# Reordered SSD convolution blocks with early group-0 diagonal work, and the slot, weight-load and y-staging changes that go with it

A Trainium2 kernel in Tile, reviewed for correctness before it was run.

## The reference

~~~python
import math
import jax, jax.numpy as jnp
from jax import lax
import numpy as np
D_MODEL = 1024
BATCH = 1
SEQ = 512
DEPTH = 2
GRID_W = 64
CTX_LEN = 256
HEAD_DIM = 64
MIX_WIDTH = D_MODEL
NA_WIDTH = MIX_WIDTH // 4
NA_HEADS = NA_WIDTH // HEAD_DIM
NA_WIN_ROWS = 8
NA_WIN_COLS = 16
SSD_WIDTH = MIX_WIDTH // 2
SSD_HEADDIM = 64
SSD_HEADS = SSD_WIDTH // SSD_HEADDIM
SSD_GROUPS = 2
SSD_HEADS_PER_GROUP = SSD_HEADS // SSD_GROUPS
SSD_STATE = 128
SSD_CONV = 5
SSD_CHUNK = 128
SSD_CONV_CH = SSD_WIDTH + 2 * SSD_GROUPS * SSD_STATE
GQA_WIDTH = MIX_WIDTH - NA_WIDTH - SSD_WIDTH
GQA_Q_HEADS = GQA_WIDTH // HEAD_DIM
GQA_KV_HEADS = GQA_Q_HEADS // 2
GQA_REP = GQA_Q_HEADS // GQA_KV_HEADS
Q_BLOCK = 128
ROPE_THETA = 10000.0
ROPE_PAIRS = HEAD_DIM // 4
NA_IN = 3 * NA_WIDTH
SSD_IN = SSD_WIDTH + SSD_CONV_CH + 2 * SSD_HEADS
GQA_IN = GQA_WIDTH + 2 * GQA_KV_HEADS * HEAD_DIM
IN_WIDTH = NA_IN + SSD_IN + GQA_IN
FFN_HIDDEN = -(-(8 * D_MODEL) // (3 * 256)) * 256
EPS = 1e-6
kernel_name = 'hybrid_na_ssd_gqa_dit_block'
def rms_norm(x, w):
    xf = x.astype(jnp.float32)
    y = xf * lax.rsqrt(jnp.mean(xf * xf, axis=-1, keepdims=True) + EPS)
    return y.astype(x.dtype) * w
def axial_rope(x, rows, cols):
    freqs = ROPE_THETA ** (-jnp.arange(ROPE_PAIRS, dtype=jnp.float32) / ROPE_PAIRS)
    def rotate(xh, pos):
        ang = pos[:, None] * freqs[None, :]
        ang = jnp.concatenate([ang, ang], axis=-1)[None, :, None, :]
        cos = jnp.cos(ang).astype(xh.dtype)
        sin = jnp.sin(ang).astype(xh.dtype)
        x1, x2 = jnp.split(xh, 2, axis=-1)
        return xh * cos + jnp.concatenate([-x2, x1], axis=-1) * sin
    half = HEAD_DIM // 2
    return jnp.concatenate([rotate(x[..., :half], rows), rotate(x[..., half:], cols)], axis=-1)
def gqa_softmax_attention(q, k, v):
    s = jnp.einsum('bqgrd,bkgd->bgrqk', q, k) * (HEAD_DIM ** -0.5)
    p = jax.nn.softmax(s.astype(jnp.float32), axis=-1).astype(v.dtype)
    return jnp.einsum('bgrqk,bkgd->bqgrd', p, v)
def neighbourhood_attention(u, u_c, rpb, ctx_out):
    b, l, _ = u.shape
    lc = u_c.shape[1]
    rows = l // GRID_W
    wh = min(NA_WIN_ROWS, rows)
    q, k, v = [t.reshape(b, rows, GRID_W, NA_HEADS, HEAD_DIM) for t in jnp.split(u, 3, axis=-1)]
    qc, kc, vc = [t.reshape(b, lc, NA_HEADS, HEAD_DIM) for t in jnp.split(u_c, 3, axis=-1)]
    scale = HEAD_DIM ** -0.5
    r = jnp.arange(rows)
    col = jnp.arange(GRID_W)
    r_start = jnp.clip(r - wh // 2, 0, rows - wh)
    rows_idx = r_start[:, None] + jnp.arange(wh)[None, :]
    c_start = jnp.clip(col - NA_WIN_COLS // 2, 0, GRID_W - NA_WIN_COLS)
    in_win = (col[None, :] >= c_start[:, None]) & (col[None, :] < c_start[:, None] + NA_WIN_COLS)
    dr = rows_idx - r[:, None] + NA_WIN_ROWS - 1
    dc = jnp.clip(col[None, :] - col[:, None] + NA_WIN_COLS - 1, 0, 2 * NA_WIN_COLS - 2)
    bias = rpb[:, dr[:, None, :, None], dc[None, :, None, :]].transpose(1, 0, 2, 3, 4)
    kb = k[:, rows_idx]
    vb = v[:, rows_idx]
    s_win = jnp.einsum('brqhd,brswhd->brhqsw', q, kb) * scale + bias[None]
    s_win = jnp.where(in_win[:, None, :], s_win, -jnp.inf)
    s_ctx = jnp.einsum('brqhd,bkhd->brhqk', q, kc) * scale
    n_win = wh * GRID_W
    s = jnp.concatenate([s_win.reshape(b, rows, NA_HEADS, GRID_W, n_win), s_ctx], axis=-1)
    p = jax.nn.softmax(s.astype(jnp.float32), axis=-1).astype(v.dtype)
    p_win = p[..., :n_win].reshape(b, rows, NA_HEADS, GRID_W, wh, GRID_W)
    p_ctx = p[..., n_win:]
    y = jnp.einsum('brhqsw,brswhd->brqhd', p_win, vb) + jnp.einsum('brhqk,bkhd->brqhd', p_ctx, vc)
    y = y.reshape(b, l, NA_WIDTH)
    y_c = None
    if ctx_out:
        y_c = gqa_softmax_attention(qc[:, :, :, None, :], kc, vc).reshape(b, lc, NA_WIDTH)
    return y, y_c
def depthwise_conv(x, w, bias):
    y = lax.conv_general_dilated(x, w[:, None, :], window_strides=(1,),
                                 padding=[(SSD_CONV // 2, SSD_CONV // 2)],
                                 dimension_numbers=('NWC', 'WIO', 'NWC'),
                                 feature_group_count=x.shape[-1])
    return y + bias
def ssd_scan(xs, dt, a, bm, cm, h0):
    b, l, h, p = xs.shape
    n = bm.shape[-1]
    nc = l // SSD_CHUNK
    xr = (xs * dt[..., None]).reshape(b, nc, SSD_CHUNK, h, p)
    br = bm.reshape(b, nc, SSD_CHUNK, h, n)
    cr = cm.reshape(b, nc, SSD_CHUNK, h, n)
    a_cum = jnp.cumsum((dt * a).reshape(b, nc, SSD_CHUNK, h), axis=2)
    seg = a_cum[:, :, :, None, :] - a_cum[:, :, None, :, :]
    causal = jnp.tril(jnp.ones((SSD_CHUNK, SSD_CHUNK), dtype=bool))[None, None, :, :, None]
    decay = jnp.exp(jnp.where(causal, seg, -jnp.inf))
    g = jnp.einsum('bcthn,bcshn->bctsh', cr, br) * decay
    y_diag = jnp.einsum('bctsh,bcshp->bcthp', g, xr)
    to_end = jnp.exp(a_cum[:, :, -1:, :] - a_cum)
    chunk_states = jnp.einsum('bcsh,bcshn,bcshp->bchpn', to_end, br, xr)
    chunk_decay = jnp.exp(a_cum[:, :, -1, :])
    def step(h_prev, inp):
        dec, st = inp
        return dec[:, :, None, None] * h_prev + st, h_prev
    h_final, h_enter = lax.scan(step, h0, (chunk_decay.transpose(1, 0, 2),
                                           chunk_states.transpose(1, 0, 2, 3, 4)))
    h_enter = h_enter.transpose(1, 0, 2, 3, 4)
    y_off = jnp.einsum('bcthn,bcth,bchpn->bcthp', cr, jnp.exp(a_cum), h_enter)
    return (y_diag + y_off).reshape(b, l, h, p), h_final
def ssd_mixer(u, u_c, conv_w, conv_b, dt_bias, a_log, d_skip, norm_w, ctx_out):
    f32 = jnp.float32
    a = -jnp.exp(a_log.astype(f32))
    def prep(v):
        b, l, _ = v.shape
        z, xbc, dt_raw = jnp.split(v, [SSD_WIDTH, SSD_WIDTH + SSD_CONV_CH], axis=-1)
        xbc = jax.nn.silu(depthwise_conv(xbc, conv_w, conv_b))
        xs, bm, cm = jnp.split(xbc, [SSD_WIDTH, SSD_WIDTH + SSD_GROUPS * SSD_STATE], axis=-1)
        xs = xs.reshape(b, l, SSD_HEADS, SSD_HEADDIM).astype(f32)
        bm = jnp.repeat(bm.reshape(b, l, SSD_GROUPS, SSD_STATE), SSD_HEADS_PER_GROUP, axis=2).astype(f32)
        cm = jnp.repeat(cm.reshape(b, l, SSD_GROUPS, SSD_STATE), SSD_HEADS_PER_GROUP, axis=2).astype(f32)
        dt = jax.nn.softplus(dt_raw.reshape(b, l, 2, SSD_HEADS).astype(f32) + dt_bias.astype(f32))
        return z, xs, bm, cm, dt
    def flip(t):
        return jnp.flip(t, axis=1)
    z, xs, bm, cm, dt = prep(u)
    zc, xsc, bmc, cmc, dtc = prep(u_c)
    h0 = jnp.zeros((u.shape[0], SSD_HEADS, SSD_HEADDIM, SSD_STATE), f32)
    yc_f, hc_f = ssd_scan(xsc, dtc[:, :, 0], a[0], bmc, cmc, h0)
    yc_b, hc_b = ssd_scan(flip(xsc), flip(dtc[:, :, 1]), a[1], flip(bmc), flip(cmc), h0)
    y_f, _ = ssd_scan(xs, dt[:, :, 0], a[0], bm, cm, hc_f)
    y_b, _ = ssd_scan(flip(xs), flip(dt[:, :, 1]), a[1], flip(bm), flip(cm), hc_b)
    def finish(yf, yb_flipped, xsd, zz):
        y = yf + flip(yb_flipped) + d_skip.astype(f32)[:, None] * xsd
        y = y.reshape(zz.shape).astype(zz.dtype) * jax.nn.silu(zz)
        return rms_norm(y, norm_w)
    y = finish(y_f, y_b, xs, z)
    y_c = finish(yc_f, yc_b, xsc, zc) if ctx_out else None
    return y, y_c
def gqa_attention(u, u_c, q_norm_w, k_norm_w, ctx_out):
    b, l, _ = u.shape
    lc = u_c.shape[1]
    kv_w = GQA_KV_HEADS * HEAD_DIM
    def prep(v, n):
        q, k, vv = jnp.split(v, [GQA_WIDTH, GQA_WIDTH + kv_w], axis=-1)
        q = rms_norm(q.reshape(b, n, GQA_Q_HEADS, HEAD_DIM), q_norm_w)
        k = rms_norm(k.reshape(b, n, GQA_KV_HEADS, HEAD_DIM), k_norm_w)
        return q, k, vv.reshape(b, n, GQA_KV_HEADS, HEAD_DIM)
    q, k, v = prep(u, l)
    qc, kc, vc = prep(u_c, lc)
    t = jnp.arange(l)
    rows = (t // GRID_W).astype(jnp.float32)
    cols = (t % GRID_W).astype(jnp.float32)
    q = axial_rope(q, rows, cols)
    k = axial_rope(k, rows, cols)
    k_all = jnp.concatenate([k, kc], axis=1)
    v_all = jnp.concatenate([v, vc], axis=1)
    nb = l // Q_BLOCK
    qb = q.reshape(b, nb, Q_BLOCK, GQA_KV_HEADS, GQA_REP, HEAD_DIM).transpose(1, 0, 2, 3, 4, 5)
    o = lax.map(lambda qi: gqa_softmax_attention(qi, k_all, v_all), qb)
    y = o.transpose(1, 0, 2, 3, 4, 5).reshape(b, l, GQA_WIDTH)
    y_c = None
    if ctx_out:
        qcg = qc.reshape(b, lc, GQA_KV_HEADS, GQA_REP, HEAD_DIM)
        y_c = gqa_softmax_attention(qcg, kc, vc).reshape(b, lc, GQA_WIDTH)
    return y, y_c
def swiglu(h, w_gate, w_up, w_down):
    return (jax.nn.silu(h @ w_gate) * (h @ w_up)) @ w_down
def setup_inputs(seed: int = 0) -> dict:
    key = jax.random.key(seed)
    ks = jax.random.split(key, 26)
    f32 = jnp.float32
    L = DEPTH
    def nrm(k, shape, scale):
        return jax.random.normal(k, shape, f32) * scale
    dt0 = jnp.exp(jax.random.uniform(ks[12], (L, 2, SSD_HEADS), f32, math.log(1e-3), math.log(1e-1)))
    return {
        'x': nrm(ks[0], (BATCH, SEQ, D_MODEL), 1.0),
        'c': nrm(ks[1], (BATCH, D_MODEL), 1.0),
        'ctx': nrm(ks[2], (BATCH, CTX_LEN, D_MODEL), 1.0),
        'c_ctx': nrm(ks[3], (D_MODEL,), 1.0),
        'mod_w': nrm(ks[4], (L, D_MODEL, 6 * D_MODEL), 0.5 * D_MODEL ** -0.5),
        'mod_b': nrm(ks[5], (L, 6 * D_MODEL), 0.01),
        'norm_attn_w': 1.0 + nrm(ks[6], (L, D_MODEL), 0.05),
        'norm_ffn_w': 1.0 + nrm(ks[7], (L, D_MODEL), 0.05),
        'w_in': nrm(ks[8], (L, D_MODEL, IN_WIDTH), D_MODEL ** -0.5),
        'na_rpb': nrm(ks[9], (L, NA_HEADS, 2 * NA_WIN_ROWS - 1, 2 * NA_WIN_COLS - 1), 0.1),
        'ssd_conv_w': nrm(ks[10], (L, SSD_CONV, SSD_CONV_CH), SSD_CONV ** -0.5),
        'ssd_conv_b': nrm(ks[11], (L, SSD_CONV_CH), 0.01),
        'ssd_dt_bias': dt0 + jnp.log(-jnp.expm1(-dt0)),
        'ssd_a_log': jnp.log(jax.random.uniform(ks[13], (L, 2, SSD_HEADS), f32, 1.0, 16.0)),
        'ssd_d': 1.0 + nrm(ks[14], (L, SSD_HEADS), 0.05),
        'ssd_norm_w': 1.0 + nrm(ks[15], (L, SSD_WIDTH), 0.05),
        'q_norm_w': 1.0 + nrm(ks[16], (L, HEAD_DIM), 0.05),
        'k_norm_w': 1.0 + nrm(ks[17], (L, HEAD_DIM), 0.05),
        'w_out': nrm(ks[18], (L, MIX_WIDTH, D_MODEL), MIX_WIDTH ** -0.5),
        'ffn_w_gate': nrm(ks[19], (L, D_MODEL, FFN_HIDDEN), D_MODEL ** -0.5),
        'ffn_w_up': nrm(ks[20], (L, D_MODEL, FFN_HIDDEN), D_MODEL ** -0.5),
        'ffn_w_down': nrm(ks[21], (L, FFN_HIDDEN, D_MODEL), FFN_HIDDEN ** -0.5),
        'final_norm_w': 1.0 + nrm(ks[22], (D_MODEL,), 0.05),
    }
def reference(x, c, ctx, c_ctx, mod_w, mod_b, norm_attn_w, norm_ffn_w, w_in, na_rpb,
              ssd_conv_w, ssd_conv_b, ssd_dt_bias, ssd_a_log, ssd_d, ssd_norm_w,
              q_norm_w, k_norm_w, w_out, ffn_w_gate, ffn_w_up, ffn_w_down, final_norm_w):
    cx = ctx
    splits = [NA_IN, NA_IN + SSD_IN]
    for i in range(DEPTH):
        ctx_out = i < DEPTH - 1
        mod = (jax.nn.silu(c) @ mod_w[i] + mod_b[i])[:, None, :]
        mod_c = (jax.nn.silu(c_ctx) @ mod_w[i] + mod_b[i])[None, None, :]
        sh_m, sc_m, g_m, sh_f, sc_f, g_f = jnp.split(mod, 6, axis=-1)
        csh_m, csc_m, cg_m, csh_f, csc_f, cg_f = jnp.split(mod_c, 6, axis=-1)
        h = rms_norm(x, norm_attn_w[i]) * (1.0 + sc_m) + sh_m
        hc = rms_norm(cx, norm_attn_w[i]) * (1.0 + csc_m) + csh_m
        ua, ub, ug = jnp.split(h @ w_in[i], splits, axis=-1)
        uca, ucb, ucg = jnp.split(hc @ w_in[i], splits, axis=-1)
        ya, yca = neighbourhood_attention(ua, uca, na_rpb[i], ctx_out)
        yb, ycb = ssd_mixer(ub, ucb, ssd_conv_w[i], ssd_conv_b[i], ssd_dt_bias[i], ssd_a_log[i],
                            ssd_d[i], ssd_norm_w[i], ctx_out)
        yg, ycg = gqa_attention(ug, ucg, q_norm_w[i], k_norm_w[i], ctx_out)
        x = x + g_m * (jnp.concatenate([ya, yb, yg], axis=-1) @ w_out[i])
        hf = rms_norm(x, norm_ffn_w[i]) * (1.0 + sc_f) + sh_f
        x = x + g_f * swiglu(hf, ffn_w_gate[i], ffn_w_up[i], ffn_w_down[i])
        if ctx_out:
            cx = cx + cg_m * (jnp.concatenate([yca, ycb, ycg], axis=-1) @ w_out[i])
            hcf = rms_norm(cx, norm_ffn_w[i]) * (1.0 + csc_f) + csh_f
            cx = cx + cg_f * swiglu(hcf, ffn_w_gate[i], ffn_w_up[i], ffn_w_down[i])
    return rms_norm(x, final_norm_w)
_drawn_inputs = setup_inputs
def setup_inputs(seed=0):
    import zlib
    import numpy as np
    out = dict(_drawn_inputs(seed))
    spreads = {}
    factors = {'mod_b': 3.386,
     'na_rpb': 35.344,
     'ssd_conv_b': 8.0,
     'ssd_d': 5.556,
     'ssd_norm_w': 3.674,
     'q_norm_w': 8.0,
     'k_norm_w': 8.0,
     'norm_ffn_w': 2.699}
    for name, (base, spread) in spreads.items():
        noise = np.random.default_rng([zlib.crc32(name.encode()), seed]).standard_normal(out[name].shape)
        drawn = base * np.exp(spread * noise) if base else spread * noise
        out[name] = __import__('jax').numpy.asarray(drawn.astype(out[name].dtype))
    for name, factor in factors.items():
        out[name] = (out[name] * factor).astype(out[name].dtype)
    return out
~~~

## The kernel before

This version passed the check below.

Parts that the change does not touch are left out, as marked.

~~~python
import math
from contextlib import ExitStack
import concourse.bass as bass
import concourse.tile as tile
from concourse import mybir
from concourse._compat import with_exitstack
F32 = mybir.dt.float32
F32R = mybir.dt.float32r
AF = mybir.ActivationFunctionType
ALU = mybir.AluOpType
AX = mybir.AxisListType
P = 128
D = 1024
KB = 8
NX = 512
NC = 256
NT = NX + NC
NHID = 22
EPS = 1e-6
L = 2
WK = [1, 0, 6, 7, 2, 3, 4, 5]
UCFG = [(0, 42, 0.5, 44, 22, 46, 47, 48), (0, 28, 0.5, 30, 0, 31, 32, 33)]
@with_exitstack
def hybrid_kernel(ctx: ExitStack, tc: tile.TileContext, a, out, dbg=None):
    nc = tc.nc
    dbg = dbg or {}
    cst = ctx.enter_context(tc.tile_pool(name="cst", bufs=1))
    sb = ctx.enter_context(tc.tile_pool(name="sb", bufs=1))
    ps = ctx.enter_context(tc.tile_pool(name="ps", bufs=1, space=bass.MemoryType.PSUM))
    dr = ctx.enter_context(tc.tile_pool(name="dr", bufs=1, space=bass.MemoryType.DRAM))
    uid = [0]
    def nm(s):
        uid[0] += 1
        return f"{s}_{uid[0]}"
    def T(pool, tag, bufs, shape, dt=F32):
        return pool.tile(shape, dt, tag=tag, bufs=bufs, name=nm(tag))
    XT = ["KA", "KA", "KB", "KB", "QN", "QN", "QN", "QN"]
    HT = ["HY"] * 4 + ["HS"] * 4 + ["HZ"] * 4 + ["PHA"] * 2 + ["PHB"] * 2
    GT = ["GV"] * 2 + ["GX"] * 4 + ["GB"] * 2 + ["GT"] * 2 + ["GC"] * 2 + ["GK", "GR", "GR", "GR"]
    BUFS = {t: (XT + HT + GT).count(t) for t in XT + HT + GT}
    BUFS.update(XFB=2, YO=1, HD=1)
    def slot(tag, dt=F32, shape=(P, NT)):
        return T(sb, tag, BUFS[tag], list(shape), dt)
    def ma(shape=(P, 776), dt=F32):
        return T(sb, "MA", 2, list(shape), dt)
    def mb(shape=(P, 776), dt=F32):
# ... lines 47 to 49 left out
    def sa(shape=(P, 256), dt=F32):
        return T(sb, "SA", 2, list(shape), dt)
    def sb_(shape=(P, 256), dt=F32):
        return T(sb, "SB", 2, list(shape), dt)
    def tiny(n):
        if n <= 16:
            return T(sb, "tiny", 14, [P, n])
        return T(sb, "tiny36", 5, [P, n]) if n <= 36 else T(sb, "tiny96", 4, [P, n])
    def ps_s():
        return T(ps, "S", 2, [P, 1024])
    def ps_t():
        return T(ps, "PT", 2, [P, 512])
    def ps_sm():
# ... lines 63 to 80 left out
    WB = {"wr": 2, "wh": 3, "wl": 3, "vh": 2, "vl": 2}
    V = nc.vector
    S = nc.scalar
    G = nc.gpsimd
    PE = nc.tensor
    POW = G
    c0 = cst.tile([P, 146], F32, name="c0", tag="c0")
# ... lines 88 to 91 left out
    ones = cst.tile([P, P], F32, name="ones", tag="ones")
    V.memset(ones, 1.0)
    mhalf = cst.tile([P, 36], F32, name="mhalf", tag="mhalf")
    V.memset(mhalf, -0.5)
    def load_consts():
        ncol = a["cpk1"].shape[1]
        c1 = cst.tile([P, ncol], F32, name="c1", tag="c1")
        nc.scalar.dma_start(c1, a["cpk1"])
        nrow = a["crow"].shape[1]
        c2 = cst.tile([P, nrow], F32, name="c2", tag="c2")
        nc.scalar.dma_start(c2, a["crow"].to_broadcast([P, nrow]))
        pos = [0, 0]
        def take(i, n):
# ... lines 105 to 114 left out
        r["sinT"] = take(0, 256)
        for k, n in (("dtb", 16), ("alog", 16), ("dsk", 8), ("qnw", 64), ("knw", 64)):
            r[k] = [take(1, n) for _ in range(L)]
        for l in range(L):
            V.tensor_scalar_mul(r["convw"][l], r["convw"][l], 0.5)
            V.tensor_scalar_mul(r["convb"][l], r["convb"][l], 0.5)
            V.tensor_scalar_mul(r["qnw"][l], r["qnw"][l], 0.125)
            S.activation(r["alog"][l], r["alog"][l], AF.Exp)
            V.tensor_scalar_mul(r["alog"][l], r["alog"][l], -1.0)
        return r
    cs = cst.tile([P, KB, 32], F32, name="cs", tag="cs")
    V.memset(cs, 0.0)
    sg0 = tiny(16)
    S.activation(sg0, cv, AF.Silu)
    V.tensor_copy(cs[:, :, 0:2], sg0.rearrange("p (k v) -> p k v", v=2))
    modT = [[None] * 12 for _ in range(L)]
    def mod_loads(l, c, tags):
        w, k = [], 0
        for tag in tags:
            if tag in ("wh", "wl"):
                wt, n = T(sb, tag, WB[tag], [P, 2, 512]), 2
            else:
                wt, n = T(sb, tag, BUFS[tag], [P, 1, 512]), 1
            src = a["mod_w"][k * P : (k + n) * P, c * 512 : (c + 1) * 512]
            nc.sync.dma_start(wt, src.rearrange("(k p) n -> p k n", p=P))
            w += [wt[:, i, :] for i in range(n)]
            k += n
        return w
    def mod_products(w, pm, tile, copy):
        for k in range(KB):
            j = k % 4
            PE.matmul(
                pm[32 * j : 32 * j + 32, 0:512], lhsT=cs[:, k, :], rhs=w[k],
                start=(k < 4), stop=(k >= 4), tile_position=(0, 32 * j),
            )
        ms = [tile() for _ in range(2)]
        for hf in range(2):
            copy(ms[hf], pm[:, hf * 256 : hf * 256 + 256])
        return ms
    def mod_sums(l, c, ms, pt):
        for i in range(4):
            o = (i % 2) * P
            PE.matmul(pt[:, 2 * i : 2 * i + 2], lhsT=ms[i // 2][:, o : o + P], rhs=sel, start=True, stop=True)
        m = cst.tile([P, 4, 2], F32, name=f"mod{l}_{c}", tag=f"mod{l}_{c}")
        V.tensor_tensor(
            m, pt[:, 0:8].rearrange("p (s v) -> p s v", v=2),
            mod_b[l][:, 4 * c : 4 * c + 4].unsqueeze(2).to_broadcast([P, 4, 2]), ALU.add,
        )
        modT[l][c] = m
    def mod_chunk(l, c, w):
        pm = ps_s()
        mod_sums(l, c, mod_products(w, pm, sa, V.tensor_copy), pm)
    def mod_steps(l, c):
        w = mod_loads(l, c, XT)
        yield
        ms = mod_products(w, ps_t(), sb_, lambda o, i_: S.activation(o, i_, AF.Copy))
        yield
        mod_sums(l, c, ms, ps_t())
    def mod_rows():
        r = []
        for i, tag in enumerate(("XFB", "XFB", "YO", "HD")):
            t = T(sb, tag, BUFS[tag], [P, 512])
            x = (ma, mb)[i % 2]([P, 512])
            nc.sync.dma_start(x, a["cvec"][:, i * 512 : i * 512 + 512].to_broadcast([P, 512]))
            S.activation(t, x, AF.Tanh, scale=0.5)
            V.scalar_tensor_tensor(t, t, 1.0, x, ALU.add, ALU.mult)
            S.activation(t, t, AF.Copy, scale=0.5)
            r.append(t)
        return r
    def mod_dots(l, c, rows, ptile):
        acc = T(sb, "macc", 2, [P, 16])
        for b in range(4):
            src = a["mod_wT"][l, 4 * c + b]
            w = T(sb, "wr", 2, [P, 1024])
            nc.sync.dma_start(w, src)
            for hf in range(2):
                wv = w[:, hf * 512 : hf * 512 + 512]
# ... lines 192 to 200 left out
        m = cst.tile([P, 4, 2], F32, name=f"mod{l}_{c}", tag=f"mod{l}_{c}")
# ... lines 202 to 209 left out
    def scale_tiles(l, which, nw):
        res = []
        for i in range(2):
            c = which * 2 + i
            t = cst.tile([P, 4, 2], F32, name=f"sc{l}_{c}", tag=f"sc{l}_{c}")
# ... lines 215 to 217 left out
            )
            res.append(t)
        return res
    def rsqrt_small(ssq, n, inv):
        v = tiny(n)
        V.tensor_scalar(out=v, in0=ssq, scalar1=inv, scalar2=EPS, op0=ALU.mult, op1=ALU.add)
        return rsqrt(v, n)
    def rsqrt(v, n):
        return refine(v, rough(v, n), n)
    def rough(v, n):
        y = tiny(n)
        POW.tensor_tensor(out=y, in0=v, in1=mhalf[:, 0:n], op=ALU.pow)
        return y
    def refine(v, y, n):
        t = tiny(n)
        V.scalar_tensor_tensor(t, y, -0.5, y, ALU.mult, ALU.mult)
        V.tensor_tensor(t, t, v, ALU.mult)
        r = tiny(n)
        V.scalar_tensor_tensor(r, t, 1.5, y, ALU.add, ALU.mult)
        return r
    def parts(ntok):
        return [(0, 0, NX)] + ([(1, NX, NT)] if ntok > NX else [])
    def split(hi, lo, src, scale=None):
# ... lines 241 to 258 left out
    def make_h(l, xT, h, pbs, part, shi, sc):
        v, c0, c1 = part
        n = c1 - c0
        for d in range(KB):
# ... lines 263 to 273 left out
            V.scalar_tensor_tensor(lo, t1, sh, hi.bitcast(F32), ALU.add, ALU.subtract)
    def load_w(src, n, to="w"):
        raw = T(sb, "wr", 2, [P, n])
        nc.sync.dma_start(raw, src)
# ... lines 278 to 280 left out
        return hi, lo
    def proj_ws(pt, wh, wl, xh, xl, nk, segs, ks=None):
        order = ks or list(range(nk))
        for k in order:
# ... lines 285 to 294 left out
    def proj_as(pt, ws, n, kper, xh, xl, t):
        for k in range(KB):
# ... lines 297 to 299 left out
            for i, (s, w) in enumerate(((h0, wh), (h0, wl), (l0, wh))):
# ... lines 301 to 303 left out
                )
    def load_half(dst, src, r0, half, n):
        nc.sync.dma_start(dst[64 * half : 64 * half + 64, 0:n].bitcast(F32), src[r0 : r0 + 64, 0:n])
    def prep_q(src, r0, n):
        Q = slot("QN", F32R)
# ... lines 309 to 311 left out
    def prep_k(src, r0):
        r = []
        for i in range(2):
            K = slot("KA" if i == 0 else "KB", F32R)
# ... lines 316 to 320 left out
    def attn(V2, xk, kts, qcols, bias, yout):
# ... lines 322 to 325 left out
        ph, pr, t2, ms = {}, {}, {}, {}
        def scores(qk, j, qi):
            Q, K1, K2 = qk()
            q0 = qcols[qi]
# ... lines 330 to 408 left out
    C = load_consts()
# ... lines 410 to 429 left out
    for l in range(L):
# ... lines 431 to 445 left out
        def spill(pt, n, name, scale, perm):
# ... lines 447 to 460 left out
            for t in (hi, lo):
                d = dr.tile([P, NT], F32, name=nm(name), tag=nm(name))
# ... lines 463 to 471 left out
        for d in range(KB):
            t = dr.tile([P, NT], F32, name=nm("xsp"), tag=f"xsp{l}_{d}")
# ... lines 474 to 511 left out
        ydr = [dr.tile([P, NT], F32, name=nm("ydr"), tag=nm("ydr")) for _ in range(4)]
# ... lines 513 to 523 left out
        def na_sets():
            for b in range(2):
# ... lines 526 to 530 left out
                for half in range(nhalf):
                    yt = []
                    def yout(pv, qi, b=b, half=half, yt=yt):
# ... lines 534 to 536 left out
                        if half < 2:
                            yv = yv.rearrange("p (r c) -> p r c", r=8)
                            ov = yv.rearrange("p r c -> p c r")[:, 16 * qi : 16 * qi + 16, :]
                            S.activation(ov, pv[:, 0:P].rearrange("p (c r) -> p c r", r=8), AF.Copy)
                            ydst = ydr[b][:, 0:512].rearrange("p (r c) -> p r c", c=64)[:, :, 32 * half : 32 * half + 32]
                        else:
                            S.activation(yv[:, qi * P : qi * P + P], pv[:, 0:P], AF.Copy)
                            ydst = ydr[b][:, 512:768]
                        if qi == 1:
                            nc.scalar.dma_start(ydst, yv)
                    if half < 2:
                        units += attn(
                            vsel, (128 * half, 128 * half + 384), [half, half + 1, half + 2, 4, 5],
                            [256 * half, 256 * half + 128], lambda j, b=b, half=half: na_bias(2 * b + j, half), yout,
                        )
                    else:
                        units += attn(vsel, None, [4, 5], [512, 640], None, yout)
                yield prep, units
        yh, yl = [None] * 8, [None] * 8
        Vg = slot("GK", F32, (P, 6, P))
        dtr = T(sb, "dtr", 1, [P, 6, 16])
        raws = [slot("GR", F32, (P, 6, P)) for _ in range(3)]
        ssr = tiny(36)
        if last:
            V.memset(ssr, 1.0)
        gqk = [None] * 3
        def head_in(pt, i, t):
            S.activation(raws[i][:, t, :], pt, AF.Copy)
            sq = sa([P, P])
            S.activation(sq, pt, AF.Square)
            o = 12 * i + 2 * t
            V.tensor_reduce(
                out=ssr[:, o : o + 2], in_=sq.rearrange("p (h c) -> p h c", c=64), op=ALU.add, axis=AX.X
            )
        def head_out(i, wvec, r, n):
            raw = raws[i]
            v4 = lambda ap: ap.rearrange("p t (h c) -> p t h c", c=64)
            v7 = lambda ap: ap.rearrange("p t (h f s c) -> p t h f s c", f=2, s=2, c=16)
            nt = n // P
            w4 = wvec.unsqueeze(1).unsqueeze(1).to_broadcast([P, nt, 2, 64])
# ... lines 577 to 590 left out
            if nt > 4:
                V.tensor_tensor(
                    v4(raw[:, 4:nt, :]), v4(raw[:, 4:nt, :]), rb[:, 4:nt].to_broadcast([P, nt - 4, 2, 64]), ALU.mult
                )
        def head_tr(i, n):
            pt = Split()
            for t in range(n // P):
                PE.transpose(pt[:, t * P : (t + 1) * P], raws[i][:, t, :], ident)
            gqk[i] = spill(pt, n, "gq", 1.0, False)
        def p_kv():
            for t in range(6):
                pt = ps_sm() if t % 2 else ps_t()
                proj_as(pt, wkv, 272, 3, hh, hl, t)
                V.tensor_copy(Vg[:, t, :], pt[:, 128:256])
                V.tensor_tensor(dtr[:, t, :], pt[:, 256:272], dtb[l], ALU.add)
                head_in(pt[:, 0:P], 0, t)
            step_md(1)
        def p_q():
            wq = [load_w(a["w_q"][l, i].rearrange("p k c -> p (k c)"), 1024) for i in range(2)]
            for t in range(ntt):
                pt = ps_sm() if t % 2 else ps_t()
                proj_as(pt, wq, 256, 4, hh, hl, t)
                for i in range(2):
                    head_in(pt[:, i * P : (i + 1) * P], 1 + i, t)
            step_md(1)
        def gqa_sets():
            for g in range(2):
                def prep(g=g):
                    kk = prep_k(gqk[0], 64 * g)
                    return [(prep_q(gqk[1 + g], 64 * j, ntok), *kk) for j in range(2)]
                def vsel(kt, j, g=g):
                    return Vg[:, kt, 64 * g : 64 * g + 64]
                units = []
                for half in range(nhalf):
                    def yout(pv, qi, g=g, half=half):
                        k = 6 + g
                        if yh[k] is None:
                            yh[k], yl[k] = (mb([P, NT], F32R) if g else slot("GV", F32R) for _ in range(2))
                        o = 256 * half + P * qi
                        split(yh[k][:, o : o + P], yl[k][:, o : o + P], pv[:, 0:P])
# ... lines 631 to 634 left out
                yield prep, units
        xs = [[slot("GX", F32, (P, 3, 256)) for _ in range(2)] for _ in range(2)]
        Bs, BT, CT, xb = [None] * 2, [None] * 2, [None] * 2, [None] * 8
        conv_end = []
        def p_xbc(b):
            conly = last and b >= 6
            w = wblk(6 + b)
            pt = Gap(ps_s())
            proj_ws(pt, w[0], w[1], hh, hl, KB, xsegs if conly else asegs)
            pt = pt.t
            wid = 512 if conly else 772
            if not conly:
                S.activation(pt[:, 512:516], ident[:, 0:4], AF.Copy, scale=0.0)
            ac = mb()
            S.activation(
# ... lines 650 to 658 left out
            S.activation(th[:, 0:wid], ac[:, 0:wid], AF.Tanh)
            o = ac if b < 4 else slot("GT" if b < 6 else "GC")
            iv = V.scalar_tensor_tensor(o[:, 0:512], th[:, 0:512], 1.0, ac[:, 0:512], ALU.add, ALU.mult)
            if not conly:
                iv = V.scalar_tensor_tensor(o[:, 512:768], th[:, 516:772], 1.0, ac[:, 516:772], ALU.add, ALU.mult)
            conv_end.append(iv.ins)
            if b >= 4:
                (BT, CT)[b // 6][b % 2] = o
            xb[b] = o
        def p_xtr(b):
            o = xb[b]
            if b < 6:
                if b >= 4:
                    Bs[b - 4] = slot("GB", F32, (P, 6, P))
                for i in range(2):
                    pt = ps_t()
                    for k in range(3):
                        t = 3 * i + k
                        PE.transpose(pt[:, k * P : (k + 1) * P], o[:, t * P : (t + 1) * P], ident)
                    src = pt[:, 0:384].rearrange("p (t c) -> p t c", c=P)
                    if b < 4:
                        dst = xs[b // 2][i][:, :, (b % 2) * P : (b % 2) * P + P]
                    else:
                        dst = Bs[b - 4][:, 3 * i : 3 * i + 3, :]
                    S.activation(dst, src, AF.Copy)
        zsp = [dr.tile([P, 6, 256], F32, name=nm("zsp"), tag=nm("zsp")) for _ in range(2)]
        def p_z(g):
            wz = [load_w(a["w_z"][l, g, i].rearrange("p k c -> p (k c)"), 1024, "w" if last and g else "v") for i in range(2)]
            for t in range(ntt):
                yield
                pt = ps_sm() if t % 2 else ps_t()
                proj_as(pt, wz, 256, 4, hh, hl, t)
                th = T(sb, "zt", 2, [P, 256])
                S.activation(th, pt[:, 0:256], AF.Tanh, scale=0.5)
                V.scalar_tensor_tensor(th, th, 1.0, pt[:, 0:256], ALU.add, ALU.mult)
                nc.scalar.dma_start(zsp[g][:, t, :], th)
            yield
        def decays():
            dtv = T(sb, "dtv", 1, [P, 6, 16])
            dA = T(sb, "dA", 1, [P, 6, 16])
            fl = lambda t: t.rearrange("p c h -> p (c h)")
            tmp = tiny(96)
            e1 = tiny(96)
            s1 = tiny(96)
            s2 = tiny(96)
            V.tensor_scalar_mul(tmp, fl(dtr), -1.0)
            V.tensor_tensor(tmp, fl(dtr), tmp, ALU.min)
# ... lines 706 to 714 left out
            V.tensor_tensor(tmp, tmp, s1, ALU.mult)
            V.scalar_tensor_tensor(fl(dtv), fl(dtr), 0.0, tmp, ALU.max, ALU.add)
            V.tensor_tensor(dA, dtv, alog[l].unsqueeze(1).to_broadcast([P, 6, 16]), ALU.mult)
            pd = ps_sm()
            for i, m in enumerate((mU, mL, mSL, mSU, ones)):
                PE.matmul(pd[:, i * 96 : (i + 1) * 96], lhsT=m, rhs=fl(dA), start=True, stop=True)
            EX = T(sb, "EX", 1, [P, 5, 6, 16])
            S.activation(EX.rearrange("p a c h -> p (a c h)"), pd[:, 0:480], AF.Exp)
            ncum = T(sb, "dtr", 1, [P, 6, 16])
            crow = []
            pc = ps_t()
            for i, m in enumerate((mU, mL)):
                PE.matmul(pc[0:96, i * P : (i + 1) * P], lhsT=fl(dA), rhs=m, start=True, stop=True)
            cT = sa()
            S.activation(cT[0:96, :], pc[0:96, 0:256], AF.Copy)
            for i in range(2):
                o = slice(8 * i, 8 * i + 8)
                V.tensor_scalar_mul(
                    ncum[:, :, o], pd[:, 96 * i : 96 * i + 96].rearrange("p (c h) -> p c h", h=16)[:, :, o], -1.0
                )
                t = dr.tile([1, 96 * P], F32, name=nm("crow"), tag=nm("crow"))
                nc.sync.dma_start(t.rearrange("o (r t) -> (o r) t", t=P), cT[0:96, i * P : (i + 1) * P])
                crow.append(t)
            tdt = T(sb, "tdt", 1, [P, 6, 16])
            V.tensor_tensor(tdt[:, :, 0:8], dtv[:, :, 0:8], EX[:, 2, :, 0:8], ALU.mult)
            V.tensor_tensor(tdt[:, :, 8:16], dtv[:, :, 8:16], EX[:, 3, :, 8:16], ALU.mult)
            return dtv, EX, ncum, crow, tdt
        p_kv()
        p_q()
        zs = [p_z(0), p_z(1)]
        next(zs[0])
        vr = tiny(36)
        V.tensor_scalar(out=vr, in0=ssr, scalar1=1.0 / 64, scalar2=EPS, op0=ALU.mult, op1=ALU.add)
        yr = rough(vr, 36)
        for b in range(8):
            p_xbc(b)
            step_md(1)
            if not last:
                for _ in range((1, 2, 2, 1, 1, 1, 1, 0)[b]):
                    next(zs[b // 4])
                if b == 3:
                    next(zs[1])
            if b == 4:
                dtv, EX, ncum, crow, tdt = decays()
            if b:
                p_xtr(b - 1)
            if b < 3:
                with tc.issue_after(conv_end[b]):
                    if b == 0:
                        r = refine(vr, yr, 36)
                    head_out(b, qnw[l] if b else knw[l], r, ntok if b else NT)
            if 2 <= b < 5:
                head_tr(b - 2, ntok if b > 2 else NT)
        def hb(ap, w):
            return ap.unsqueeze(2).to_broadcast([P, ap.shape[1], w])
        ych = list(range(ntt))
        rows_in = []
        y = []
        def ysl(g, c):
            return y[g][c // 3][:, c % 3, :]
        def xsl(g, c):
            return xs[g][c // 3][:, c % 3, :].rearrange("p (h q) -> p h q", q=64)
        def diag(c, g):
            h0 = 4 * g
            E, Wb = T(sb, "wh", 3, [P, 4, P]), T(sb, "wl", 3, [P, 4, P])
            for i, t in enumerate((E, Wb)):
                o = (16 * c + 8 * i + h0) * P
                d_ = nc.sync.dma_start(t.rearrange("p h t -> p (h t)"), crow[i][:, o : o + 512].to_broadcast([P, 512]))
            rows_in.append(d_.ins)
            yield
            with tc.issue_after(exps[-1]):
                for h in range(4):
                    o = 8 + h0 + h
                    S.activation(Wb[:, h, :], Wb[:, h, :], AF.Identity, bias=ncum[:, c, o : o + 1])
            yield
            for h in range(4):
                o = h0 + h
                V.scalar_tensor_tensor(E[:, h, :], E[:, h, :], ncum[:, c, o : o + 1], Wb[:, h, :], ALU.add, ALU.min)
            yield
            S.activation(E, E, AF.Exp)
            pg = ps_sm()[:, 0:P]
            cs_ = slice(c * P, (c + 1) * P)
            PE.matmul(pg, lhsT=BT[g][:, cs_], rhs=CT[g][:, cs_], start=True, stop=True)
            gu, gl = sa([P, P]), sb_([P, P])
            V.tensor_tensor(gu, pg, mU, ALU.mult)
            V.tensor_tensor(gl, pg, mL, ALU.mult)
            xfb = ma([P, 2, 4, 64])
            for i in range(2):
                G.tensor_tensor(
                    out=xfb[:, i], in0=xsl(g, c), in1=hb(dtv[:, c, 8 * i + h0 : 8 * i + h0 + 4], 64), op=ALU.mult
                )
            yield
            V.tensor_tensor(Wb, E, gl.unsqueeze(1).to_broadcast([P, 4, P]), ALU.mult)
            V.tensor_tensor(E, E, gu.unsqueeze(1).to_broadcast([P, 4, P]), ALU.mult)
            yield
            py = ps_sm()[:, 0:256]
            for h in range(4):
                o = py[:, h * 64 : h * 64 + 64]
                PE.matmul(o, lhsT=E[:, h, :], rhs=xfb[:, 0, h, :], start=True, stop=False)
                PE.matmul(o, lhsT=Wb[:, h, :], rhs=xfb[:, 1, h, :], start=False, stop=True)
            ydst = ysl(g, c)
            V.tensor_tensor(ydst, py, ydst, ALU.add)
        def skip(c):
            for g in range(2):
                G.tensor_tensor(
                    out=ysl(g, c).rearrange("p (h q) -> p h q", q=64), in0=xsl(g, c),
                    in1=hb(dsk[l][:, 4 * g : 4 * g + 4], 64), op=ALU.mult,
                )
        fo = [4, 5, 0, 1, 2, 3]
        bo = [5, 4, 3, 2, 1, 0]
        def steps():
            hs = [None, None]
            seq = [(i, dd) for i in range(6) for dd in range(2)]
            def weigh(i, dd):
                if i == 5:
                    return None
                c = (fo, bo)[dd][i]
                xe = T(sb, "XFB", 2, [P, 8, 64])
                for g in range(2):
                    G.tensor_tensor(
                        out=xe[:, 4 * g : 4 * g + 4, :], in0=xsl(g, c),
                        in1=hb(tdt[:, c, 8 * dd + 4 * g : 8 * dd + 4 * g + 4], 64), op=ALU.mult,
                    )
                return xe
            for i, dd in seq:
# ... lines 840 to 843 left out
                if i < 5:
                    if i > 0:
                        hd = T(sb, "HD", 1, [P, 8, 64])
                        V.tensor_tensor(
                            hd, hs[dd].rearrange("p (h q) -> p h q", q=64), hb(EX[:, 4, c, ho], 64), ALU.mult
                        )
                    pst = ps_t()
                    for g in range(2):
                        PE.matmul(
                            pst[:, g * 256 : g * 256 + 256], lhsT=Bs[g][:, c, :],
                            rhs=xe[:, 4 * g : 4 * g + 4, :], start=True, stop=True,
                        )
                    ns = slot("HS")[:, 0:512]
                    if i == 0:
                        S.activation(ns, pst, AF.Copy)
                    else:
                        V.tensor_tensor(ns, pst, hd.rearrange("p h q -> p (h q)"), ALU.add)
                yield
                if i > 0 and c in ych:
                    py = ps_t()
                    for g in range(2):
                        PE.matmul(
                            py[:, g * 256 : g * 256 + 256], lhsT=CT[g][:, c * P : (c + 1) * P],
                            rhs=hs[dd][:, g * 256 : g * 256 + 256], start=True, stop=True,
                        )
                    yo = T(sb, "YO", 1, [P, 8, 64])
                    V.tensor_tensor(yo, py.rearrange("p (h q) -> p h q", q=64), hb(EX[:, dd, c, ho], 64), ALU.mult)
                    yof = yo.rearrange("p h q -> p (h q)")
                    for g in range(2):
                        G.tensor_tensor(out=ysl(g, c), in0=ysl(g, c), in1=yof[:, g * 256 : g * 256 + 256], op=ALU.add)
                hs[dd] = ns
                yield
        zt = []
        def load_z():
            with tc.issue_after(rows_in[-1]):
                for g in range(2):
                    for i in range((ntt + 2) // 3):
                        n = min(3, ntt - 3 * i)
                        t = slot("HZ").rearrange("p (t c) -> p t c", c=256)
                        nc.sync.dma_start(t[:, 0:n, :], zsp[g][:, 3 * i : 3 * i + n, :])
                        zt.append(t)
        YT = ["GX"] * 4 + ["GB"] * 2 + ["GT"] * 2
        def gate(c0, c1):
            nz = (ntt + 2) // 3
            ssy = tiny(4)
            for i, c in enumerate((c0, c1)):
                for g in range(2):
                    yy = ysl(g, c)
                    V.scalar_tensor_tensor(yy, yy, 0.5, zt[g * nz + c // 3][:, c % 3, :], ALU.mult, ALU.mult)
                    sq = sa()
                    S.activation(sq, yy, AF.Square, accum_out=ssy[:, 2 * g + i : 2 * g + i + 1])
            ss2 = tiny(2)
            V.tensor_tensor(ss2, ssy[:, 0:2], ssy[:, 2:4], ALU.add)
            ry = rsqrt_small(ss2, 2, 1.0 / 512)
            for i, c in enumerate((c0, c1)):
                for g in range(2):
                    S.activation(ysl(g, c), ysl(g, c), AF.Copy, scale=ry[:, i : i + 1])
        def y_out(b):
            k = 2 + b
            yh[k], yl[k] = (slot(t, F32R) for t in YT[2 * b : 2 * b + 2])
            for t0 in range(0, ntt, 3):
                n = min(3, ntt - t0)
                pt = ps_t()
                for t in range(n):
                    PE.transpose(
                        pt[:, t * P : (t + 1) * P], ysl(b // 2, t0 + t)[:, (b % 2) * P : (b % 2) * P + P], ident
                    )
                cc = slice(t0 * P, (t0 + n) * P)
                split(yh[k][:, cc], yl[k][:, cc], pt[:, 0 : n * P], ssdnw[l][:, b : b + 1])
        def y_in(b):
            src = ma([P, NT])
            nc.sync.dma_start(src[:, 0:ntok], ydr[b][:, 0:ntok])
            yh[b] = slot("GR", F32R)
            yl[b] = slot("GR", F32R) if b else mc([P, NT], F32R)
            split(yh[b][:, 0:ntok], yl[b][:, 0:ntok], src[:, 0:ntok])
        units = []
        for si, (prep, us) in enumerate(list(na_sets()) + list(gqa_sets())):
            units += [(si, prep, u) for u in us]
        preps = {}
        nu = len(units)
        def scores(i):
            if i >= nu:
                return
            si, prep, u = units[i]
            if si not in preps:
                preps[si] = prep()
                if si == 3:
                    for t in XT:
                        xT.append(slot(t))
                    for d in dA:
                        nc.sync.dma_start(xT[d][:, 0:ntok], xsp[d][:, 0:ntok])
            u[0](lambda: preps[si][u[4]])
            if i + 2 < nu and units[i + 2][2][5]:
                units[i + 2][2][5]()
        def spread_over(n, u0, u1):
            return [u0 + (u1 - u0) * i / n for i in range(n)]
        for _ in md:
            pass
        xT = []
        dA = [0, 2, 4, 5, 1, 3, 6, 7]
        dch = ([4, 5] if not last else []) + [0, 3, 1, 2]
        dgs = [diag(c, g) for c in dch for g in range(2)]
        nd = len(dgs)
        st_ = steps()
        def tick(t):
            with tc.issue_after(conv_end[-1]):
                tick_(t)
        def tick_(t):
            if t % 3 == 1 and t // 3 + 1 < nd:
                next(dgs[t // 3 + 1])
            for k in range(t // 3, t // 3 - 2, -1):
                if 0 <= k < nd and 0 < t - 3 * k < 6:
                    next(dgs[k], None)
        U = UCFG[l]
        ev = [(u, 0, lambda t=t: tick(t)) for t, u in enumerate(spread_over(3 * nd + 3, U[0], U[1]))]
        ev += [(u, 1, lambda: next(st_, None)) for u in spread_over(36, U[2], U[3])]
        if not last:
            ev.append((U[4], 2, lambda: gate(4, 5)))
        ev.append((14, 2, load_z))
        ev.append((U[5], 2, lambda: gate(1, 2)))
        ev.append((U[6], 2, lambda: gate(0, 3)))
        ev.append((3 * nu / 4, 2, lambda: y_in(1)))
        ev.append((3 * nu / 4 + 2, 2, lambda: y_in(0)))
        ev += [(U[7] + b, 3, lambda b=b: y_out(b)) for b in range(4)]
        ev.sort(key=lambda e: e[0:2])
        def events(u):
            while ev and ev[0][0] <= u:
                ev.pop(0)[2]()
        next(dgs[0])
        if last:
            next(zs[1])
        else:
            scores(0)
        for n, _ in enumerate(z for g in zs for z in g):
            if last and n == 5:
                scores(0)
            if n == (6 if last else 1):
                scores(1)
                units[0][2][1]()
        y += [[slot("HY").rearrange("p (t c) -> p t c", c=256) for _ in range(2)] for _ in range(2)]
        skip(dch[0])
        with tc.issue_after(norms[-1]):
            for c in dch[1:]:
                skip(c)
        pend = None
        for i in range(nu):
            scores(i + 2)
            events(i)
            if i + 1 < nu:
                units[i + 1][2][1]()
            units[i][2][2]()
            events(i + 0.5)
            if pend:
                pend()
            pend = units[i][2][3]
        pend()
        acc = None
        def residual(d, pt, which, prts, sqacc):
            nonlocal acc
            for v, c0, c1 in prts:
                V.scalar_tensor_tensor(
                    xT[d][:, c0:c1], pt[:, c0:c1], mod_ap(l, which, d, v), xT[d][:, c0:c1], ALU.mult, ALU.add
                )
            if not sqacc:
                return None
            c0, c1 = prts[0][1], prts[-1][2]
            if d == 0:
                acc = mc([P, NT])
                sq = acc[:, c0:c1]
            else:
                sq = mb([P, NT])[:, c0:c1]
            S.activation(sq, xT[d][:, c0:c1], AF.Square)
            if 0 < d < KB - 1:
                V.tensor_tensor(acc[:, c0:c1], acc[:, c0:c1], sq, ALU.add)
            return sq
        def token_sums(src, n):
            pq = ps_sm()
            for tb in range(n):
                ins = PE.matmul(
                    pq[:, tb : tb + 1], lhsT=src[:, tb * P : (tb + 1) * P], rhs=ones[:, 0:1], start=True, stop=True
                )
            return pq[:, 0:n], ins.ins
        fin = False
        def tail_blocks(load, nk, xh, xl, which, order, then):
            d0, d1 = KB - 2, KB - 1
            ws = [load(d) for d in (d0, d1)]
            pts = [ps_s() for _ in ws]
            rs = []
            ins = None
            def block(i, part):
                c = [part[1:]]
                last_ = proj_ws(pts[i], ws[i][0], ws[i][1], xh, xl, nk, c, order)
                return last_, residual(d0 + i, pts[i], which, [part], True)
            def sums(part, sq):
                _, c0, c1 = part
                n = (c1 - c0) // P
                qa, _ = token_sums(acc[:, c0:c1], n)
                qs, ins = token_sums(sq, n)
                va, v = tiny(n), tiny(n)
                V.tensor_scalar(out=va, in0=qa, scalar1=1.0 / D, scalar2=EPS, op0=ALU.mult, op1=ALU.add)
                V.scalar_tensor_tensor(v, qs, 1.0 / D, va, ALU.mult, ALU.add)
                return rsqrt(v, n), ins
            def row(part, r_):
                rs.append(r_ if fin and last else spread(r_, part[2] - part[1]))
            block(0, tparts[0])
            _, sq = block(1, tparts[0])
# ... lines 1050 to 1220 left out
def kernel(**inputs):
# ... lines 1222 to 1226 left out
    for k, v in arrs.items():
        arrays[f"in_{k}_dram"] = v
        aps[k] = nc.dram_tensor(f"in_{k}_dram", v.shape, mybir.dt.from_np(v.dtype), kind="ExternalInput").ap()
    o = nc.dram_tensor("out_0_dram", (512, 1024), F32, kind="ExternalOutput").ap()
# ... lines 1231 to 1235 left out
~~~

## The change

The change starts the group-0 diagonal part of the SSD scan while the remaining convolution blocks are still being projected. The x, B and C blocks are reordered to `(4, 6, 0, 1, 5, 7, 2, 3)`, so that everything group 0 needs exists after four blocks. Early results are staged in the DRAM tile `ysp` and loaded into the y tiles once those have their slots. The streamed modulation chunks move off the KA, KB and SB slots onto XFB, YO, HD and MA, which leaves the first ones for the early diagonal tiles.

~~~diff
--- before.py
+++ after.py
@@ -164,11 +164,13 @@
     def mod_chunk(l, c, w):
         pm = ps_s()
         mod_sums(l, c, mod_products(w, pm, sa, V.tensor_copy), pm)
     def mod_steps(l, c):
-        w = mod_loads(l, c, XT)
+        w = mod_loads(l, c, ["XFB", "XFB", "YO", "HD"] + ["QN"] * 4)
         yield
-        ms = mod_products(w, ps_t(), sb_, lambda o, i_: S.activation(o, i_, AF.Copy))
+        m = ma([P, 512])
+        halves = iter((m[:, 0:256], m[:, 256:512]))
+        ms = mod_products(w, ps_t(), lambda: next(halves), lambda o, i_: S.activation(o, i_, AF.Copy))
         yield
         mod_sums(l, c, ms, ps_t())
     def mod_rows():
         r = []
@@ -603,17 +605,17 @@
                 proj_as(pt, wkv, 272, 3, hh, hl, t)
                 V.tensor_copy(Vg[:, t, :], pt[:, 128:256])
                 V.tensor_tensor(dtr[:, t, :], pt[:, 256:272], dtb[l], ALU.add)
                 head_in(pt[:, 0:P], 0, t)
-            step_md(1)
+                step_md(t % 3 // 2)
         def p_q():
             wq = [load_w(a["w_q"][l, i].rearrange("p k c -> p (k c)"), 1024) for i in range(2)]
             for t in range(ntt):
                 pt = ps_sm() if t % 2 else ps_t()
                 proj_as(pt, wq, 256, 4, hh, hl, t)
                 for i in range(2):
                     head_in(pt[:, i * P : (i + 1) * P], 1 + i, t)
-            step_md(1)
+                step_md(t % 3 // 2)
         def gqa_sets():
             for g in range(2):
                 def prep(g=g):
                     kk = prep_k(gqk[0], 64 * g)
@@ -682,9 +684,9 @@
                         dst = Bs[b - 4][:, 3 * i : 3 * i + 3, :]
                     S.activation(dst, src, AF.Copy)
         zsp = [dr.tile([P, 6, 256], F32, name=nm("zsp"), tag=nm("zsp")) for _ in range(2)]
         def p_z(g):
-            wz = [load_w(a["w_z"][l, g, i].rearrange("p k c -> p (k c)"), 1024, "w" if last and g else "v") for i in range(2)]
+            wz = [load_w(a["w_z"][l, g, i].rearrange("p k c -> p (k c)"), 1024, "v") for i in range(2)]
             for t in range(ntt):
                 yield
                 pt = ps_sm() if t % 2 else ps_t()
                 proj_as(pt, wz, 256, 4, hh, hl, t)
@@ -738,34 +740,8 @@
             tdt = T(sb, "tdt", 1, [P, 6, 16])
             V.tensor_tensor(tdt[:, :, 0:8], dtv[:, :, 0:8], EX[:, 2, :, 0:8], ALU.mult)
             V.tensor_tensor(tdt[:, :, 8:16], dtv[:, :, 8:16], EX[:, 3, :, 8:16], ALU.mult)
             return dtv, EX, ncum, crow, tdt
-        p_kv()
-        p_q()
-        zs = [p_z(0), p_z(1)]
-        next(zs[0])
-        vr = tiny(36)
-        V.tensor_scalar(out=vr, in0=ssr, scalar1=1.0 / 64, scalar2=EPS, op0=ALU.mult, op1=ALU.add)
-        yr = rough(vr, 36)
-        for b in range(8):
-            p_xbc(b)
-            step_md(1)
-            if not last:
-                for _ in range((1, 2, 2, 1, 1, 1, 1, 0)[b]):
-                    next(zs[b // 4])
-                if b == 3:
-                    next(zs[1])
-            if b == 4:
-                dtv, EX, ncum, crow, tdt = decays()
-            if b:
-                p_xtr(b - 1)
-            if b < 3:
-                with tc.issue_after(conv_end[b]):
-                    if b == 0:
-                        r = refine(vr, yr, 36)
-                    head_out(b, qnw[l] if b else knw[l], r, ntok if b else NT)
-            if 2 <= b < 5:
-                head_tr(b - 2, ntok if b > 2 else NT)
         def hb(ap, w):
             return ap.unsqueeze(2).to_broadcast([P, ap.shape[1], w])
         ych = list(range(ntt))
         rows_in = []
@@ -773,17 +749,22 @@
         def ysl(g, c):
             return y[g][c // 3][:, c % 3, :]
         def xsl(g, c):
             return xs[g][c // 3][:, c % 3, :].rearrange("p (h q) -> p h q", q=64)
-        def diag(c, g):
+        def diag(c, g, early=False):
             h0 = 4 * g
-            E, Wb = T(sb, "wh", 3, [P, 4, P]), T(sb, "wl", 3, [P, 4, P])
+            if early:
+                E, Wb = (slot(t, F32, (P, 4, P)) for t in ("KA", "KB"))
+            else:
+                E, Wb = T(sb, "wh", 3, [P, 4, P]), T(sb, "wl", 3, [P, 4, P])
             for i, t in enumerate((E, Wb)):
                 o = (16 * c + 8 * i + h0) * P
                 d_ = nc.sync.dma_start(t.rearrange("p h t -> p (h t)"), crow[i][:, o : o + 512].to_broadcast([P, 512]))
             rows_in.append(d_.ins)
             yield
-            with tc.issue_after(exps[-1]):
+            with ExitStack() as q:
+                if not early:
+                    q.enter_context(tc.issue_after(exps[-1]))
                 for h in range(4):
                     o = 8 + h0 + h
                     S.activation(Wb[:, h, :], Wb[:, h, :], AF.Identity, bias=ncum[:, c, o : o + 1])
             yield
@@ -805,22 +786,74 @@
                 )
             yield
             V.tensor_tensor(Wb, E, gl.unsqueeze(1).to_broadcast([P, 4, P]), ALU.mult)
             V.tensor_tensor(E, E, gu.unsqueeze(1).to_broadcast([P, 4, P]), ALU.mult)
+            if early:
+                ydst = T(sb, "zt", 2, [P, 256])
+                skip(c, g, ydst)
+            else:
+                ydst = ysl(g, c)
             yield
             py = ps_sm()[:, 0:256]
             for h in range(4):
                 o = py[:, h * 64 : h * 64 + 64]
                 PE.matmul(o, lhsT=E[:, h, :], rhs=xfb[:, 0, h, :], start=True, stop=False)
                 PE.matmul(o, lhsT=Wb[:, h, :], rhs=xfb[:, 1, h, :], start=False, stop=True)
-            ydst = ysl(g, c)
             V.tensor_tensor(ydst, py, ydst, ALU.add)
-        def skip(c):
-            for g in range(2):
-                G.tensor_tensor(
-                    out=ysl(g, c).rearrange("p (h q) -> p h q", q=64), in0=xsl(g, c),
-                    in1=hb(dsk[l][:, 4 * g : 4 * g + 4], 64), op=ALU.mult,
-                )
+            if early:
+                nc.sync.dma_start(ysp[:, c, :], ydst)
+        def skip(c, g, dst):
+            G.tensor_tensor(
+                out=dst.rearrange("p (h q) -> p h q", q=64), in0=xsl(g, c),
+                in1=hb(dsk[l][:, 4 * g : 4 * g + 4], 64), op=ALU.mult,
+            )
+        dch = ([4, 5] if not last else []) + [0, 3, 1, 2]
+        ech = dch[0 : 5 if not last else 4]
+        ysp = dr.tile([P, 6, 256], F32, name=nm("ysp"), tag=nm("ysp"))
+        p_kv()
+        p_q()
+        zs = [p_z(0), p_z(1)]
+        next(zs[0])
+        vr = tiny(36)
+        V.tensor_scalar(out=vr, in0=ssr, scalar1=1.0 / 64, scalar2=EPS, op0=ALU.mult, op1=ALU.add)
+        yr = rough(vr, 36)
+        egs = [diag(c, 0, True) for c in ech]
+        et = 0
+        def early(n):
+            nonlocal et
+            for _ in range(n):
+                if et == 0:
+                    next(egs[0])
+                et += 1
+                with tc.issue_after(conv_end[-1]):
+                    for k in range(len(egs)):
+                        if 0 < et - 4 * k < 6:
+                            next(egs[k], None)
+                    if et % 4 == 2 and et // 4 + 1 < len(egs):
+                        next(egs[et // 4 + 1])
+        order = (4, 6, 0, 1, 5, 7, 2, 3)
+        for i, b in enumerate(order):
+            p_xbc(b)
+            step_md(1)
+            if i == 3:
+                dtv, EX, ncum, crow, tdt = decays()
+            if i >= 4:
+                early((2, 2, 2, 2)[i - 4] if last else (2, 3, 3, 3)[i - 4])
+            for _ in range(((1, 1, 1, 1, 1, 1, 0, 0) if last else (1, 2, 2, 1, 1, 1, 1, 0))[i]):
+                next(zs[i // 4])
+            if i == 3:
+                next(zs[1])
+            if i:
+                p_xtr(order[i - 1])
+            if 4 <= i < 7:
+                early(3 if last else (4, 3, 3)[i - 4])
+            if i < 3:
+                with tc.issue_after(conv_end[i]):
+                    if i == 0:
+                        r = refine(vr, yr, 36)
+                    head_out(i, qnw[l] if i else knw[l], r, ntok if i else NT)
+            if 2 <= i < 5:
+                head_tr(i - 2, ntok if i > 2 else NT)
         fo = [4, 5, 0, 1, 2, 3]
         bo = [5, 4, 3, 2, 1, 0]
         def steps():
             hs = [None, None]
@@ -881,8 +914,11 @@
                         n = min(3, ntt - 3 * i)
                         t = slot("HZ").rearrange("p (t c) -> p t c", c=256)
                         nc.sync.dma_start(t[:, 0:n, :], zsp[g][:, 3 * i : 3 * i + n, :])
                         zt.append(t)
+        def load_y():
+            for c in ech:
+                nc.sync.dma_start(ysl(0, c), ysp[:, c, :])
         YT = ["GX"] * 4 + ["GB"] * 2 + ["GT"] * 2
         def gate(c0, c1):
             nz = (ntt + 2) // 3
             ssy = tiny(4)
@@ -940,10 +976,9 @@
         for _ in md:
             pass
         xT = []
         dA = [0, 2, 4, 5, 1, 3, 6, 7]
-        dch = ([4, 5] if not last else []) + [0, 3, 1, 2]
-        dgs = [diag(c, g) for c in dch for g in range(2)]
+        dgs = [diag(c, g) for c in dch for g in range(2) if g or c not in ech]
         nd = len(dgs)
         st_ = steps()
         def tick(t):
             with tc.issue_after(conv_end[-1]):
@@ -959,8 +994,9 @@
         ev += [(u, 1, lambda: next(st_, None)) for u in spread_over(36, U[2], U[3])]
         if not last:
             ev.append((U[4], 2, lambda: gate(4, 5)))
         ev.append((14, 2, load_z))
+        ev.append((1, -1, load_y))
         ev.append((U[5], 2, lambda: gate(1, 2)))
         ev.append((U[6], 2, lambda: gate(0, 3)))
         ev.append((3 * nu / 4, 2, lambda: y_in(1)))
         ev.append((3 * nu / 4 + 2, 2, lambda: y_in(0)))
@@ -969,23 +1005,20 @@
         def events(u):
             while ev and ev[0][0] <= u:
                 ev.pop(0)[2]()
         next(dgs[0])
-        if last:
-            next(zs[1])
-        else:
-            scores(0)
+        scores(0)
         for n, _ in enumerate(z for g in zs for z in g):
-            if last and n == 5:
-                scores(0)
-            if n == (6 if last else 1):
+            if n == 1:
                 scores(1)
                 units[0][2][1]()
         y += [[slot("HY").rearrange("p (t c) -> p t c", c=256) for _ in range(2)] for _ in range(2)]
-        skip(dch[0])
+        skip(dch[0], 1, ysl(1, dch[0]))
         with tc.issue_after(norms[-1]):
             for c in dch[1:]:
-                skip(c)
+                for g in range(2):
+                    if g or c not in ech:
+                        skip(c, g, ysl(g, c))
         pend = None
         for i in range(nu):
             scores(i + 2)
             events(i)
~~~

## The check

The check is the build for the chip, then a run in the instruction-level simulator with its race detector on. The run must end, and the outputs must be finite and agree with the reference within bounds. The ways it can end:

A. it passes
B. a data race: two accesses to the same memory (SBUF, PSUM or DRAM) that nothing orders, a PSUM bank conflict among them
C. a semaphore race: a wait that different increments can meet, or an increment or clear that is not ordered with a wait and can change what the wait sees
D. deadlock or hang: instructions wait on each other for ever, whether the build finds the cycle, the simulator stops, or the run times out
E. NaN or inf turns up in an output or on the way
F. wrong values: finite, but they differ from the reference by more than the check allows
G. a read of memory that was never written or still holds another tile's data, or an access out of bounds
H. the build refuses the kernel: no space, an operand or instruction that the hardware rules do not allow, or a check of the builder such as low-precision accumulation
I. the chip stops the program with an error

## The review, before the run

**Block order and transposes (least trust).** `p_xtr(b)` is the only writer of the token-major tiles `xs` and `Bs`. For `b < 4` it fills `xs[b // 2][i][:, :, (b % 2) * P : (b % 2) * P + P]`.
- The old loop called `p_xtr(b - 1)`. That covered 0..6, and the missing call for 7 did nothing because of `if b < 6`.
- The new loop calls `p_xtr(order[i - 1])` for i = 1..7, which is blocks 4, 6, 0, 1, 5, 7, 2.
- The last entry of `order` is now 3, a real x block. No call for it follows the loop or appears in any later hunk.

Columns 128:256 of every token row of `xs[1][0]` and `xs[1][1]` (heads 6 and 7) are therefore never written. Block 3's convolution result in `xb[3]` has no reader.

The tiles do get their slots, because `p_xtr(2)` writes columns 0:128. Readers of the missing half:
- In layer 0 the first reader in program order is `skip(dch[0], 1, ysl(1, dch[0]))`. With c = 4 it reads `xs[1][1][:, 1, :]`, slot columns 256..511, of which 384..511 were never filled.
- `weigh` and `diag(c, 1)` read the same half.

Those bytes are either untouched or left by an earlier GX tile. The simulator refuses the read in either case. No dependency can help, since no writer exists.

**Early inputs.** Group 0 needs blocks 4, 6, 0 and 1. The `xfb` step for the first chunk runs at et = 3, after `p_xtr(1)` at i = 4. `decays()` runs at i = 3, before the first row load. Safe.

**Early step counts.** Generator k starts at et = 4k − 2 and ends at 4k + 5.
- Layer 0 has five chunks and needs 21 steps. It gets 2+3+3+3 plus 4+3+3 = 21.
- The last layer has four chunks and needs 17. It gets 8 + 9 = 17.

**KA/KB.** Chunk k+2 loads at 4k + 6, after chunk k ends, so at most two tiles are live against two slots. All are finished before `scores(0)` calls `prep_k`.

**zt.** The early `ydst` lives from 4k + 4 to 4k + 5. The `p_z` temporaries use the other buffer.

**MA.** In layer 0, `xfb` of chunk 2 is live across `p_xbc` at i = 6. Its last readers are PE matmuls that do not depend on the new convolution, so a slot comes free. In the last layer the `xfb` made at et = 15 spans `p_xbc` at i = 7, with its Vector multiply held by `issue_after`. The second MA slot should still be free there. No cycle found.

**Modulation.** Weight tiles are [P,1,512], which fits XFB, YO and HD at 512 columns. The two halves of `m` are plain slices. Safe.

**p_z.**
- Layer 0: zs[0] gets all six tiles in i = 0..3. zs[1] gets three, leaving three.
- Last layer: four, then two, leaving two. `n == 1` is reached in both.
- The vh/vl pair for zs[1] loads after zs[0]'s last use in program order.

**ysp and y.** `load_y` at u = 1 precedes any accumulation by `steps()` into y, which starts only at i > 0. `skip` and `dgs` leave out exactly the (c, 0) pairs in `ech`. The DRAM tile is tracked as `zsp` is. No race seen.

**Not visible.** `wblk(6 + b)` is now called out of order. It takes an explicit index, so it is probably indifferent to order.

The missing transpose for block 3 decides it. The main doubt is whether it is reported as an unwritten or stale read, or as a NaN.

A 3%, B 2%, C 1%, D 6%, E 20%, F 4%, G 61%, H 2%, I 1%

Forecast: G

## The result

The version read memory that it had not written, or went out of bounds.

~~~text
RuntimeError: Attempt to read data for sbuf tensor GX_234_1012 (id: 188) accessed memory that's potentially conflicting with
  - GX_32_192 (line 36, id: 33)
~~~

## The repair

A later version passed the same check. Against the failing version:

~~~diff
--- before.py
+++ after.py
@@ -1003,18 +1003,19 @@
         ev += [(U[7] + b, 3, lambda b=b: y_out(b)) for b in range(4)]
         ev.sort(key=lambda e: e[0:2])
         def events(u):
             while ev and ev[0][0] <= u:
                 ev.pop(0)[2]()
         next(dgs[0])
         scores(0)
         for n, _ in enumerate(z for g in zs for z in g):
             if n == 1:
+                p_xtr(order[-1])
                 scores(1)
                 units[0][2][1]()
         y += [[slot("HY").rearrange("p (t c) -> p t c", c=256) for _ in range(2)] for _ in range(2)]
         skip(dch[0], 1, ysl(1, dch[0]))
         with tc.issue_after(norms[-1]):
             for c in dch[1:]:
                 for g in range(2):
                     if g or c not in ech:
                         skip(c, g, ysl(g, c))
~~~

## Why

**The fault.** `p_xtr(b)` is the only code shown that fills the token-major x tiles. For `b < 4` it writes `xs[b // 2][i][:, :, (b % 2) * P : (b % 2) * P + P]`. The call trails one iteration behind the convolution: `if i: p_xtr(order[i - 1])`. Eight iterations give seven calls, and the last block in the list gets none.

Before the change the list was 0..7, so the block left out was 7. That is a C block, and `if b < 6` makes its call do nothing. The change sets `order = (4, 6, 0, 1, 5, 7, 2, 3)`. The calls are now for 4, 6, 0, 1, 5, 7 and 2, and the one left out is 3, a real x block. Nothing else shown of the failing version calls `p_xtr(3)`.

For b = 3 the destination is columns 128:256 of each of the three token rows of `xs[1][0]` and `xs[1][1]`. Block 2 does write columns 0:128 of the same tiles, so the tiles are given GX slots and look live. The other half of each row keeps the bytes of whichever tile held the slot before.

**The message.** A read of `GX_234_1012` touched bytes that still belong to `GX_32_192`. Line 36 is the `pool.tile` call inside `T`, through which these tiles are made, so it does not identify the maker of the older tile. The low number 32 places that tile early in the kernel.

The first reader in code order is `skip(dch[0], 1, ysl(1, dch[0]))`. In layer 0 it has c = 4, so it reads `xs[1][1][:, 1, :]`, slot columns 256..511. Columns 384..511 of these were never written. `weigh` and `diag(c, 1)` read the same missing half later.

**The repair.** It is one line, `p_xtr(order[-1])`, under `if n == 1`. It makes the missing transposes and copies, so it supplies the data and does not merely quiet the check.

It is reached once in each layer:
- In layer 0, `zs[0]` is already at its final yield and `zs[1]` has three tiles left, so n runs 0, 1, 2.
- In the last layer two tiles are left, so n runs 0, 1.

The call stands before the `skip` calls that follow this loop (the earlier ones, in the early `diag`, read only group 0) and before the unit loop that drives `steps()` and the remaining `diag` work. The `next(dgs[0])` ahead of it only issues row loads. Writers therefore precede readers in code order, and the dependencies can be tracked.

Nothing shown ties the correction to n = 1 in particular. A call straight after the `for i, b in enumerate(order)` loop should also supply the data (not run).

**What has nothing to do with it.** The repair leaves these unchanged, and the later version passes with them: the early `diag` on KA and KB, `ysp` and `load_y`, the modulation tags, the `p_z` weight tags and the `zt` staging.

**Not settled.** The message does not name the reading instruction, which of the two `xs[1]` tiles is `GX_234_1012`, or the layer. The early owner suggests layer 0.

## On a chip

By the code, yes: with no writer for that half, the chip would use the previous contents of the GX slot as x for heads 6 and 7, and those heads' diagonal, state and skip terms would be wrong in both layers, with nothing in the code to raise an error. This rests on the code alone; no chip run is shown.

## The review in hindsight

The review named the cause and the letter. The deciding step was to list the calls of a loop that trails by one, before and after the reorder: "The old loop called `p_xtr(b - 1)`. That covered 0..6, and the missing call for 7 did nothing because of `if b < 6`." Set against the new last entry, 3, this showed a block with no transpose. The review then noted that block 2's write still gives the tiles their slots, and so looked for unwritten bytes and not for an unwritten tile.

It left open whether the bytes were "either untouched or left by an earlier GX tile", and gave NaN 20%. The tool settled that as the second. The visible lines show that GX slots are reused across phases and layers, but not who held these slots first in layer 0, so leaving open whose bytes they were was reasonable.

Its closed suspicions, such as the early step counts, the KA and KB slots, MA, and `ysp` before `load_y`, are consistent with the repaired version passing with that code unchanged.

## What to carry to other kernels

When a loop runs a second stage one item behind the first, write out which item never gets that stage and why that was harmless. Reordering the list moves the omission to another item, and a guard such as `if b < 6` may no longer cover it. Check coverage by columns as well as by tile: a tile half filled by another block has its slot and its name, but the unwritten half still holds whatever was there before, such as an earlier tile's data.
